# A change to a kernel

A Trainium2 kernel in Tile. Each change is traced through the code before it is run; then its result is given, and at the end why.

## The inputs

From the reference program:

~~~python
D_MODEL = 1024
BATCH = 1
SEQ = 2048
DEPTH = 1
DEC_BATCH = 8
DEC_SEQ = 8
PAST_LEN = 2048
PAGE_SIZE = 128
D_MIX = D_MODEL
A_WIDTH = D_MIX // 2
A_GROUPS = 4
A_GROUP_DIM = A_WIDTH // A_GROUPS
CHUNK = 128
B_WIDTH = D_MIX - A_WIDTH
B_HEADS = 8
B_HEAD_DIM = B_WIDTH // B_HEADS
ROT_DIM = B_HEAD_DIM // 4
ROPE_THETA = 500000.0
DILATED_CONFIGS = ((128, 1), (512, 4), (2048, 16))
WIN_MAX = 2048
MAX_DIL = 16
BAND = 128
EPS = 1e-6
IN_COLS = 3 * A_WIDTH + 4 * B_WIDTH
kernel_name = "hymba_gmlp_dilated_attn_step"
_drawn_inputs = setup_inputs
def setup_inputs(seed: int = 0) -> dict:
    key = jax.random.key(seed)
    ks = jax.random.split(key, 16)
    w_buf = min(WIN_MAX, PAST_LEN)
    nrm = jax.random.normal
    f32 = jnp.float32
    return {
        "x_prompt": nrm(ks[0], (BATCH, SEQ, D_MODEL), f32),
        "x_sample": nrm(ks[1], (DEC_BATCH, DEC_SEQ, D_MODEL), f32),
        "cache_k_win": nrm(ks[2], (DEC_BATCH, w_buf, B_HEADS, B_HEAD_DIM), f32),
        "cache_v_win": nrm(ks[3], (DEC_BATCH, w_buf, B_HEADS, B_HEAD_DIM), f32),
        "norm_g": 1.0 + 0.1 * nrm(ks[4], (D_MODEL,), f32),
        "w_in": nrm(ks[5], (D_MODEL, IN_COLS), f32) * D_MODEL ** -0.5,
        "ln_v_g": 1.0 + 0.1 * nrm(ks[6], (A_WIDTH,), f32),
        "ln_v_b": 0.1 * nrm(ks[7], (A_WIDTH,), f32),
        "w_spatial": 0.5 * nrm(ks[8], (A_GROUPS, CHUNK, CHUNK), f32) * CHUNK ** -0.5,
        "b_spatial": 1.0 + 0.1 * nrm(ks[9], (A_GROUPS, CHUNK), f32),
        "gn_a": 1.0 + 0.1 * nrm(ks[10], (A_WIDTH,), f32),
        "gn_b": 1.0 + 0.1 * nrm(ks[11], (B_WIDTH,), f32),
        "w_out": nrm(ks[12], (D_MIX, D_MODEL), f32) * D_MIX ** -0.5,
        "final_g": 1.0 + 0.1 * nrm(ks[13], (D_MODEL,), f32),
    }
def setup_inputs(seed=0):
    import zlib
    import numpy as np
    out = dict(_drawn_inputs(seed))
    spreads = {}
    factors = {}
    for name, (base, spread) in spreads.items():
        noise = np.random.default_rng([zlib.crc32(name.encode()), seed]).standard_normal(out[name].shape)
        drawn = base * np.exp(spread * noise) if base else spread * noise
        out[name] = __import__('jax').numpy.asarray(drawn.astype(out[name].dtype))
    for name, factor in factors.items():
        out[name] = (out[name] * factor).astype(out[name].dtype)
    return out
~~~

## The kernel

This version passes the check below. Parts that the changes do not touch are left out, as marked.

~~~python
import numpy as np
import concourse.bass as bass
import concourse.tile as tile
import concourse.bacc as bacc
from concourse import mybir
from concourse.bass_utils import run_bass_kernel_spmd
import concourse._compat as _compat
def _quiet(msg, *args, **kwargs):
    pass
_compat.warn_once_per_call_stack = _quiet
_compat.log.warn_once_per_call_stack = _quiet
dt = mybir.dt
F32, F32R, F16, BF16, I32 = dt.float32, dt.float32r, dt.float16, dt.bfloat16, dt.int32
AF = mybir.ActivationFunctionType
ALU = mybir.AluOpType
AX = mybir.AxisListType
PSUM = bass.MemoryType.PSUM
DRAM = bass.MemoryType.DRAM
P = 128
D = 1024
S = 2048
NT = S // P
H = 8
E = 64
W = 512
DB = 8
T = 8
PAST = 2048
EPS = 1e-6
GC = 0.044715
GS = 0.7978845608028654
NEG = -1e30
LN1024 = 6.931471805599453
VW = 2 * E + 1
XB = 4
HB = 4
CB = 1
PF = 2
XSC = 1024.0
EN = {'p': 'gpsimd', 'd': 'vector'}
E1N = 'pp'
E0N = 'pp'
DN = 'dp'
DL = 2
NS0 = 3
SLOT = 15
CHN = 1
PACE = (0, 1, 0)
GAP = 0
HQ = None
HK = ('g', 'q')
HV = ('g', 'k')
BH = ((0, ('w', 'q')), (1, ('r', 0)), (5, ('r', 1)))
PFIRST = 1
PNEXT = (1, 2)
WSC = 8192.0
MXB = 2
SPRI = 0
QS = (1, 1, 0, 0, 0)
NG = 2
GL = 5
NE = -8
WPRI = 0
KB = 2
SMB = 5
PB = 4
PTB = 10
DVELO = ()
VL = 3
TC = 600.0
PRE = 24000.0
LAG1 = 6
LAG3 = 100
SCHED = dict(schedule_with_timeline_sim=True)
# ... lines 75 to 79 left out
NK = 11
G = 2 * T * 4
def f32(ap):
    return ap.bitcast(F32)
class Filler:
    def __init__(self, gen, rate=1.0):
        self.gen = gen
        self.rate = rate
        self.owed = 0.0
        self.done = False
    def pull(self, cost):
        self.owed += cost * self.rate
        while self.owed > 0 and not self.done:
            try:
                self.owed -= next(self.gen)
            except StopIteration:
                self.done = True
    def drain(self):
        self.pull(1e12)
def kernel_body(tc, a):
    nc = tc.nc
    pe, act, dve, pool, sp = nc.tensor, nc.scalar, nc.vector, nc.gpsimd, nc.sync
    VQ, OQ, XQ, LQ, YQ = ((sp, act, pool)[i] for i in QS)
    cons = tc.alloc_tile_pool(name="cons", bufs=1)
    dram = tc.alloc_tile_pool(name="dram", bufs=1, space=DRAM)
    common = tc.alloc_tile_pool(name="common", bufs=3)
    wp = tc.alloc_tile_pool(name="wp", bufs=6)
    psP = tc.alloc_tile_pool(name="psP", bufs=2, space=PSUM)
    psT = tc.alloc_tile_pool(name="psT", bufs=2, space=PSUM)
    def const(pool_, name, shape, src, dtype=F32):
        t = pool_.tile(shape, dtype, name=name, bufs=1)
        sp.dma_start(t, src)
        return t
    ng = const(cons, "ng", [P, 8], a["ng"])
    powers = cons.tile([P, 2, 2], F32, name="powers")
    dve.memset(powers[:, 0], -0.5)
    dve.memset(powers[:, 1], 0.5)
    ones = cons.tile([P, P], F32, name="ones")
    dve.memset(ones, 1.0)
    ssa = cons.tile([P, NT + 1], F32, name="ssa")
    qsc = cons.tile([P, 3], F32, name="qsc")
    qsi = cons.tile([P, 5], F32, name="qsi")
    gc = cons.tile([P, 2], F32, name="gc")
    xd = dram.tile([NT, P, 16, P], F16, name="xd")
    xsd = dram.tile([P, 8, P], F16, name="xsd")
    qd = dram.tile([S, 4, 2 * P], F16, name="qd")
    kd = dram.tile([S, H, 3 * E], F16, name="kd")
    vd = dram.tile([4, S, 2 * VW], F16, name="vd")
    vd1 = dram.tile([S, 4, 2 * VW], F16, name="vd1")
    vsd = dram.tile([64, W], F32, name="vsd")
    hd = dram.tile([S + 64, W], F32, name="hd")
    brd = dram.tile([12, S, 2 * (E + 2)], F32, name="brd")
    def rsqrt(out, src, n):
        pool.tensor_tensor(out, src, powers[:out.shape[0], 0, 0:n], op=ALU.pow)
    def keep(i, token):
        tc.stamp_issue_order_token(i.ins, token)
        tc_last[0] = i.ins
    tc_last = [None]
    tc_prod = [None]
# ... lines 139 to 141 left out
    AFTER = mybir.DependencyInfo(mybir.DependencyClass.NoSync, mybir.DependencyReason.DATA)
    MM = 216.0
    def hold(ii, key):
        if key is not None:
            tc.add_manual_dep(ii.ins, small[key].name, AFTER, reason="behind a chain that others wait for")
    def pace(ii, what):
        if tc_prod[0] is not None and PACE[what]:
            tc.add_manual_dep(ii.ins, tc_prod[0].name, AFTER, reason="not ahead of its place among the products")
    def load_weights(src, gcol, name, ring=None, dves=(), pool_=wp, out_raws=None, held=None):
        sc = cons.tile([P, 6], F32, name=f"ws_{name}")
        gs = cons.tile([P, 2, 8], F32, name=f"wg_{name}")
        out = [None, None, sc]
        raws = out_raws if out_raws is not None else []
        def steps():
            for k in range(8):
                raw = ring(k) if ring else common.tile([P, W], F32, name="raw", tag="stg", bufs=8)
                raws.append(raw)
                pace(sp.dma_start(raw, src[k * P:(k + 1) * P]), 0)
                junk = common.tile([P, W], BF16, name="junk", tag="junk", bufs=2)
                if k in dves:
                    hold(dve.tensor_tensor_reduce(junk, raw, raw, 1.0, 0.0, op0=ALU.mult, op1=ALU.add,
                                                  accum_out=gs[:, 0, k:k + 1]), held)
                else:
                    pace(act.activation(junk, raw, AF.Square, accum_out=gs[:, 0, k:k + 1]), 1)
                yield 0.0
            dve.tensor_tensor(gs[:, 1], gcol, gcol, op=ALU.mult)
            dve.tensor_tensor(gs[:, 0], gs[:, 0], gs[:, 1], op=ALU.mult)
            dve.tensor_reduce(sc[:, 2:3], gs[:, 0], axis=AX.X, op=ALU.add)
            ps = psT.tile([P, W], F32, name="ps_w", tag="T")
            small["w", name] = pe.matmul(ps[:, 0:1], ones, sc[:, 2:3], start=True, stop=True).ins
            dve.tensor_scalar(sc[:, 3:4], ps[:, 0:1], 1e-30, None, op0=ALU.max)
            dve.tensor_scalar(sc.bitcast(I32)[:, 4:5], sc.bitcast(I32)[:, 3:4], 1, 0x7F800000,
                              op0=ALU.logical_shift_right, op1=ALU.bitwise_and)
            dve.tensor_scalar(sc[:, 1:2], sc[:, 4:5], 2.0 ** 63, None, op0=ALU.mult)
            dve.reciprocal(sc[:, 5:6], sc[:, 1:2])
            small["g", name] = dve.tensor_scalar(gs[:, 1], gcol, sc[:, 5:6], WSC, op0=ALU.mult, op1=ALU.mult).ins
            dve.tensor_scalar(sc[:, 0:1], sc[:, 1:2], 1.0 / (WSC * XSC), None, op0=ALU.mult)
            lo = out[1] = pool_.tile([P, 8, W], F16, name=f"wl_{name}", tag="w")
            hi = out[0] = pool_.tile([P, 8, W], F16, name=f"wh_{name}", tag="w")
            for k in range(8):
                ii = act.activation(hi[:, k], raws[k], AF.Copy, scale=gs[:, 1, k:k + 1])
                if k >= CHN:
                    hold(ii, ("lo", name, k - CHN))
                small["lo", name, k] = dve.scalar_tensor_tensor(lo[:, k], raws[k], gs[:, 1, k:k + 1], hi[:, k],
                                                                op0=ALU.mult, op1=ALU.subtract).ins
                yield 0.0
        return out, steps()
    def load_xT(t):
        xt = []
        for g in range(2):
            x = ph1.tile([P, 4, P], F32, name="xt", tag="x", bufs=XB)
            sp.dma_start(x, a["xT"][t][:, 4 * g:4 * g + 4])
            xt.append(x)
        return xt
    def parts(xh, t):
        if t < NT:
            return [(xh[:, k], xh[:, 8 + k]) for k in range(8)]
        return [(xh[:, k], None) for k in range(8)]
    def load_parts(t):
        xh = common.tile([P, 16, P], F16, name="xh", tag="xh", bufs=HB)
        if t < NT:
            XQ.dma_start(xh, xd[t])
        else:
            sp.dma_start(xh[:, 0:8], xsd)
        return parts(xh, t)
    def split_half(xh, x, rb, t, g, e1, e2):
        c = slice(4 * g, 4 * g + 4)
        n = P if t < NT else 64
        e1.tensor_tensor(x, x, rb[:, None, 0:n].to_broadcast([P, 4, n]), op=ALU.mult)
        hi, lo = (xh[:, c], xh[:, 8 + 4 * g:12 + 4 * g]) if t < NT else (xh[:, c, 0:64], xh[:, c, 64:128])
        act.activation(hi, x, AF.Copy)
        e2.tensor_tensor(lo, x, hi, op=ALU.subtract)
        if g == 1:
            sp.dma_start(xd[t] if t < NT else xsd, xh if t < NT else xh[:, 0:8])
    def product(hT, w, out, step=4):
        hi, lo = w[:2]
        n = 0
        for k, (hh, hl) in enumerate(hT):
            ops = [(hh, hi), (hh, lo)] + ([(hl, hi)] if hl is not None else [])
            for i, (l, r) in enumerate(ops):
                ii = pe.matmul(out, l, r[:, k], start=(k == 0 and i == 0), stop=(k == 7 and i == len(ops) - 1))
                if behind:
                    tc.add_manual_dep(ii.ins, behind.pop().name, AFTER, reason="products spread over the sample attention")
                tc_prod[0] = ii.ins
                if ticks[0] is not None:
                    ticks[0]()
                n += 1
                if n == step:
                    yield n * MM
                    n = 0
        yield n * MM
    def fold(ps, pool_, tag):
        z = pool_.tile([64, W], F32, name="z", tag=tag, bufs={"stg": 8, "g": MXB}.get(tag, 2))
        act.activation(z, ps[64:128], AF.Copy)
        dve.tensor_add(z, ps[0:64], z)
        return z
    c2 = tc.alloc_tile_pool(name="c2", bufs=1)
    mx_ = tc.alloc_tile_pool(name="mx", bufs=1)
    ph1 = tc.alloc_tile_pool(name="ph1", bufs=2)
    sam = tc.alloc_tile_pool(name="sam", bufs=2)
    samk = tc.alloc_tile_pool(name="samk", bufs=2, side="right")
    psA = tc.alloc_tile_pool(name="psA", bufs=1, space=PSUM)
    psR = tc.alloc_tile_pool(name="psR", bufs=2, space=PSUM)
    w_in = a["w_in"]
    ringed = []
    def wring(k):
        if k % 2 == 0:
            pool_, tag = ((samk, "kr"), (sam, "vr"))[k == 6]
            ringed.append(pool_.tile([P, 2, W], F32, name="raw", tag=tag, bufs=3))
        return ringed[-1][:, k % 2]
    x0 = sam.tile([P, 8, 64], F32, name="xt", tag="vr", bufs=3)
    sp.dma_start(x0, a["xsT"])
    x0 = [x0[:, 0:4], x0[:, 4:8]]
    ident = const(cons, "ident", [P, P], a["c_ident"])
    wq_raw = []
    wq, wq_s = load_weights(w_in[:, 3 * W:4 * W], ng, "q", None, (1, 3, 5, 7), out_raws=wq_raw)
    wk, wk_s = load_weights(w_in[:, 4 * W:5 * W], ng, "k", wring, (1, 3, 5, 7), held=HK)
    wv, wv_s = load_weights(w_in[:, 5 * W:6 * W], ng, "v", None, (1, 3, 5, 7), held=HV)
    WS = {0: wq, 1: wk, 2: wv}
    def power_scale(i):
        dve.tensor_scalar(qsi[:, i:i + 1], WS[i][2][:, 1:2], 1.0 / 512.0, None, op0=ALU.mult)
        dve.reciprocal(qsc[:, i:i + 1], qsi[:, i:i + 1])
    def rope(qk, cos, sin, rows):
        v = qk.rearrange("p (n e) -> p n e", e=E)[:, :, 0:16]
        n = v.shape[1]
        ta = ph1.tile([P, 16, 16], F32, name="ropa", tag="ropa", bufs=1)
        tb = ph1.tile([P, 16, 16], F32, name="ropb", tag="ropb", bufs=1)
        dve.tensor_tensor(ta[:rows, :n], v, cos[:, None, :].to_broadcast([rows, n, 16]), op=ALU.mult)
        dve.tensor_tensor(tb[:rows, :n], v, sin[:, None, :].to_broadcast([rows, n, 16]), op=ALU.mult)
        dve.tensor_add(v[:, :, 0:8], ta[:rows, :n, 0:8], tb[:rows, :n, 8:16])
        dve.tensor_add(v[:, :, 8:16], ta[:rows, :n, 8:16], tb[:rows, :n, 0:8])
    def row_scale(t, x):
        n = P if t < NT else 64
        sq = [ph1.tile([P, 4, P], F32, name="sq", tag="sq") for _ in range(2)]
        for s_, x_ in zip(sq, x):
            small["sq", t] = act.activation(s_[:, :, :n], x_, AF.Square).ins
        a_, b_ = (s_[:, :, :n] for s_ in sq)
        pool.tensor_tensor(a_, a_, b_, op=ALU.add)
        dve.tensor_add(b_[:, 0:2], a_[:, 0:2], a_[:, 2:4])
        dve.tensor_add(b_[:, 0], b_[:, 0], b_[:, 1])
        ps = psR.tile([P, W], F32, name="ps_r", tag="R")
        small["r", t] = pe.matmul(ps[:n, 0:1], b_[:, 0], ones[:, 0:1], start=True, stop=True).ins
        ss = ph1.tile([P, 2], F32, name="ss", tag="ss")
        dve.tensor_scalar(ss[:n, 0:1], ps[:n, 0:1], 1.0 / (D * XSC * XSC), EPS / (XSC * XSC), op0=ALU.mult, op1=ALU.add)
        rsqrt(ss[:n, 1:2], ss[:n, 0:1], 1)
        if t in (0, NT):
            rstd[t] = cons.tile([P, 1], F32, name=f"rstd{t}")[:n]
            dve.tensor_scalar(rstd[t], ss[:n, 1:2], 1.0 / XSC, None, op0=ALU.mult)
        dg = ph1.tile([P, P], F32, name="dg", tag="dg")
        dve.tensor_scalar(dg[:n, 0:n], ident[:n, 0:n], ss[:n, 1:2], None, op0=ALU.mult)
        ps = psR.tile([P, W], F32, name="ps_d", tag="R")
        small["d", t] = pe.matmul(ps[:, 0:n], ones[:n], dg[:n, 0:n], start=True, stop=True).ins
        rb = ph1.tile([P, P], F32, name="rb", tag="rb")
        act.activation(rb[:, 0:n], ps[:, 0:n], AF.Copy)
        return rb
    QK, VT, rstd = {}, {}, {}
    def rearr(dst, t):
        return dst.rearrange("(r a) h c -> a r (h c)", r=16)[8 * t:8 * t + 8]
    def after(t, i, ps, rs=None, held=None):
        rows = P if t < NT else 64
        if rs is None:
            rs = WS[i][2][:rows, 0:1]
        elif t == NT:
            ps = ps[:rows]
        if t == NT and i:
            ps = fold(ps, ph1, "vt")
        if i < 2:
            if i == 0:
                QK[t] = ph1.tile([P, 2 * W], F32, name="qk", tag="qk", bufs=3)
            qk = QK[t][:rows, i * W:(i + 1) * W]
            hold(act.activation(qk, ps[:rows], AF.Copy, scale=rs), held)
            if t == NT:
                rope(qk, srop[:, 0], srop[:, 1], rows)
                sample_operands(qk, i)
                if i:
                    sp.dma_start(a["k_new"], qk)
                return
            rope(qk, ropc[:, t], rops[:, t], rows)
            if i:
                sp.dma_start(a["k_win"][t * P:(t + 1) * P], qk)
            return
        vt = VT[t] = ph1.tile([P, W], F32, name="vt", tag="vt")
        act.activation(vt[:rows], ps[:rows], AF.Copy, scale=rs)
        if t == NT:
            sp.dma_start(vsd, vt[:rows])
            sp.dma_start(a["v_new"], vt[:rows])
            return
        sp.dma_start(a["v_win"][t * P:(t + 1) * P], vt)
    def halves(t, i):
        if i < 2:
            qk = QK[t][:, i * W:(i + 1) * W]
            q3 = qk.rearrange("p (h e) -> p h e", h=H)
            s = qsc[:, i:i + 1]
            if i == 0:
                st = ph1.tile([P, H, P], F16, name="q16", tag="q16")
                act.activation(st[:, :, 0:E], q3, AF.Copy, scale=s)
                dve.scalar_tensor_tensor(st[:, :, E:P], q3, s, st[:, :, 0:E], op0=ALU.mult, op1=ALU.subtract)
                sp.dma_start(qd[t * P:(t + 1) * P].rearrange("s g c -> s (g c)"), st.rearrange("p h c -> p (h c)"))
            else:
                st = ph1.tile([P, H, 3, E], F16, name="k16", tag="k16", bufs=KB)
                act.activation(st[:, :, 0:3:2], q3[:, :, None, :].to_broadcast([P, H, 2, E]), AF.Copy, scale=s)
                dve.scalar_tensor_tensor(st[:, :, 1], q3, s, st[:, :, 0], op0=ALU.mult, op1=ALU.subtract)
                sp.dma_start(rearr(kd, t), st.rearrange("p h x c -> p (h x c)"))
            return
        r0 = t * P
        vt = VT[t]
        vs = ph1.tile([P, H, VW], F16, name="vs", tag="vs")
        v3 = vt.rearrange("p (h e) -> p h e", h=H)
        act.activation(vs[:, :, 0:E], v3, AF.Copy, scale=qsc[:, 2:3])
        dve.memset(vs[:, :, E:E + 1], 1.0)
        dve.scalar_tensor_tensor(vs[:, :, E + 1:VW], v3, qsc[:, 2:3], vs[:, :, 0:E],
                                 op0=ALU.mult, op1=ALU.subtract)
        sp.dma_start(vd[:, r0:r0 + P].rearrange("g s x -> s g x"), vs.rearrange("p (g h) x -> p g (h x)", g=4))
        sp.dma_start(vd1[r0:r0 + P].rearrange("(r a) g x -> a r (g x)", a=8), vs.rearrange("p h x -> p (h x)"))
    ck, cv = a["cache_k"], a["cache_v"]
    opd = dram.tile([3, P, W], F32, name="opd")
    ops = {}
    def operand(pool_, i, load=False):
        o = ops[i] = pool_.tile([P, DB, 4, 2 * T] if i == 0 else [P, 4, P], F32, name=("qbd", "ktn")[i], bufs=1)
        flat = o.rearrange("p b j t -> p (b j t)") if i == 0 else o.rearrange("p j k -> p (j k)")
        if load:
            sp.dma_start(flat, opd[i])
        else:
            dve.memset(o, 0.0)
        return o, lambda: sp.dma_start(opd[i], flat)
    ott = cons.tile([P, 4, DB * T], F32, name="ott")
    def sample_operands(qk, i):
        ps = psT.tile([P, 4, DB * T], F32, name="ps_n", tag="T")
        for j in range(4):
            pe.transpose(ps[:, j], qk[:, j * P:(j + 1) * P], ident[:64, :64])
        o, store = operand(sam, i)
        if i:
# ... lines 374 to 380 left out
    NC = 5
    def cache_rows(c, b, g):
        if g < 4:
            return c[b].rearrange("(p r) c -> p (r c)", r=16)[:, 2 * g * W:(2 * g + 2) * W]
        first = c[b, PAST - 4 * P + 8:PAST - 4 * P + 9, 0:1]
        return bass.AP(tensor=c.tensor, offset=first.offset, ap=[[16 * W, 32], [2 * W, 4], [1, 2 * W]])
    done = []
    def pull_sample(fill, c, lag):
        with tc.high_priority(offset=SPRI):
            fill.pull(c)
        behind.clear()
        if len(done) > lag:
            behind.append(done[-1 - lag])
    class Sample:
        def __init__(self, sam, samk, pso, step):
            self.sam, self.samk, self.step = sam, samk, step
            self.mask = const(samk, "smask", [P, 10 + DB, T], a["c_smask"])
            self.ps = pso.tile([P, W], F32, name="ps_q", bufs=1)
            self.po = pso.tile([P, 4, 2 * T], F32, name="ps_o", bufs=1)
            self.raws = {"kr": {}, "vr": {}}
        def load(self, c, key, u):
            if u is None or u in self.raws[key]:
                return
            pool_ = self.samk if key == "kr" else self.sam
            r = self.raws[key][u] = pool_.tile([P, 2, W], F32, name=key, tag=key, bufs=3)
            sp.dma_start(r.rearrange("p n c -> p (n c)"), cache_rows(c, *u))
        def scores(self, b, g, kts, sm):
            o = (g // 2 % 2) * 4 + (g % 2) * 2
            for i in range(2 if g < NC - 1 else 3):
                for j in range(4):
                    c = (o + i) * G + j * 2 * T
                    k = kts[j // 2][:, j % 2, i * P:(i + 1) * P] if i < 2 else ops[1][:, j]
                    ii = pe.matmul(self.ps[:, c:c + 2 * T], k, ops[0][:, b, j], start=True, stop=True)
                    yield
            done.append(ii.ins)
            if g in (0, 2):
                return
# ... lines 418 to 423 left out
        def attend(self, b, sm):
            sam, po = self.sam, self.po
            mx = sam.tile([P, 3, G], F32, name="mx", tag="mx", bufs=3)
# ... lines 427 to 430 left out
            ps = psT.tile([P, W], F32, name="ps_x", tag="T")
            pe.transpose(ps[0:G, 0:P], mx[:, 0], ident)
            dve.tensor_reduce(mx[0:G, 2, 0:1], ps[0:G, 0:P], axis=AX.X, op=ALU.max)
            dve.tensor_scalar(mx[0:G, 1], ident[0:G, 0:G], mx[0:G, 2, 0:1], None, op0=ALU.mult)
# ... lines 435 to 437 left out
            ps = psT.tile([P, W], F32, name="ps_b", tag="T")
            pe.matmul(ps[:, 0:G], ones[0:G], mx[0:G, 1], start=True, stop=True)
            dve.tensor_tensor(sm, sm, ps[:, None, 0:G].to_broadcast([P, NK, G]), op=ALU.subtract)
            act.activation(sm, sm, AF.Exp, scale=0.125)
# ... lines 442 to 445 left out
            ps = psT.tile([P, W], F32, name="ps_n", tag="T")
            pe.matmul(ps[:, 0:G], ones, mx[:, 0], start=True, stop=True)
            dve.reciprocal(mx[:, 2], ps[:, 0:G])
            yield True
            zero = ops[1][:, 0, DB * T:]
            keep(pe.matmul(po.rearrange("p j c -> p (j c)"), self.raws["vr"][(b, 0)][:, 0, 0:P], zero,
                           start=True, stop=False), "v")
            for g in range(NC):
                vr = self.raws["vr"].pop((b, g))
                if g + 2 < NC:
                    self.load(cv, "vr", (b, g + 2))
                for i in range(2 if g < NC - 1 else 3):
                    for j in range(4):
                        v = (vr[:, i] if i < 2 else self.vn)[:, j * P:(j + 1) * P]
                        ii = pe.matmul(po[:, j], v, sm[:, 2 * g + i, j * 2 * T:(j + 1) * 2 * T],
                                       start=False, stop=(g == NC - 1 and i == 2 and j == 3))
                        keep(ii, "v")
                        yield
                done.append(ii.ins)
                if g + 1 < NC:
                    yield True
# ... lines 467 to 470 left out
        def stage(self, work):
            for end in work:
                yield self.step
                if end:
                    return
            self.active.remove(work)
        def batches(self, bs, keys_done=None):
            self.vn = self.sam.tile([P, W], F32, name="vn", bufs=1)
# ... lines 479 to 482 left out
            else:
                sp.dma_start(self.vn, opd[2])
            bs = list(bs)
            chunks = [(b, g) for b in bs for g in range(NC)]
            nxt = iter(chunks)
            late, self.active = [], []
            sms = {}
            for _ in range(2):
                self.load(ck, "kr", next(nxt, None))
            for b, g in chunks + [(None, g) for g in range(NC)]:
                if b is not None:
                    if g == 0:
                        sms[b] = self.sam.tile([P, NK, G], F32, name="sm", tag="sm", bufs=3)
                    kr = self.raws["kr"].pop((b, g))
                    self.load(ck, "kr", next(nxt, None))
                kts = []
                for x in range(2):
                    if b is not None:
                        ps = psT.tile([P, 2, 2 * P], F32, name="ps_k", tag="T")
                        for y in range(2):
                            for i in range(2):
                                j = 2 * x + y
                                pe.transpose(ps[:, y, i * P:(i + 1) * P], kr[:, i, j * P:(j + 1) * P], ident)
                                yield self.step
                        kt = self.samk.tile([P, 2, 2 * P], F32, name="kt", tag="ktt", bufs=4)
                        act.activation(kt, ps, AF.Copy)
                        kts.append(kt)
                    if x and late:
                        u = late.pop()
                        for _ in self.scores(*u):
                            yield self.step
                        if u[1] == NC - 1:
                            self.active.append(self.attend(u[0], sms.pop(u[0])))
                            if b is None and keys_done:
                                keys_done()
                    for work in list(self.active):
                        yield from self.stage(work)
                if b is not None:
                    late.append((b, g, kts, sms[b]))
            while self.active:
                yield from self.stage(self.active[0])
    def sample_out():
        ps = psT.tile([DB * T, 4, P], F32, name="ps_t", tag="T")
        for j in range(4):
            pe.transpose(ps[:, j], ott[:, j], ident)
        return ps.rearrange("p j c -> p (j c)")
    c2done = {}
    def mixer_consts():
        c2done["lng"] = const(c2, "lng", [P, W], a["ln_g"][None, :].to_broadcast([P, W]))
        c2done["lnb"] = const(c2, "lnb", [P, W], a["ln_b"][None, :].to_broadcast([P, W]))
        c2done["bsp"] = const(c2, "bsp", [P, 4], a["bs"])
        c2done["bss"] = const(c2, "bss", [64, 4], a["bss"])
        wt = c2.tile([P, 4, P], F32, name="wt")
        ws = mx_.tile([P, 4, P], F32, name="ws", tag="g", bufs=MXB)
        tril = mx_.tile([P, P], F32, name="tril", tag="va", bufs=MXB)
        sp.dma_start(tril, a["c_tril"])
        sp.dma_start(ws, a["wsT"])
        pool.tensor_tensor(wt, ws, tril[:, None, :].to_broadcast([P, 4, P]), op=ALU.mult)
        bd = c2.tile([64, 4, 64], F32, name="bd")
        b8 = mx_.tile([64, 4, T], F32, name="b8", tag="sc", bufs=2)
        sp.dma_start(b8, a["wsB"])
        bm = mx_.tile([64, DB, T], F32, name="bm", tag="u", bufs=MXB)
        sp.dma_start(bm, a["c_bdm"])
        for g in range(4):
            pool.tensor_tensor(bd[:, g].rearrange("p (b i) -> p b i", b=DB),
                               b8[:, g, None, :].to_broadcast([64, DB, T]), bm, op=ALU.mult)
        c2done["wt"], c2done["bd"] = wt, bd
    hT, xs = {}, {}
    def begin(t):
        xh = common.tile([P, 16, P], F16, name="xh", tag="xh", bufs=HB)
        hT[t] = parts(xh, t)
        return row_scale(t, xs[t]), xh
    def direct(t, behind_=()):
        n = P if t < NT else 64
        xg = []
        for g in range(2):
            x = samk.tile([P, 4, P], F32, name="xg", tag="ktt", bufs=4)
            c = slice(4 * g, 4 * g + 4)
            DENG[t < NT].tensor_tensor(x[:, :, 0:n], xs[t][g], ng[:, c, None].to_broadcast([P, 4, n]), op=ALU.mult)
            xg.append(x)
        ps = psP.tile([P, W], F32, name="ps_p", tag="P")
        for k in range(8):
            ii = pe.matmul(ps[:n], xg[k // 4][:, k % 4, 0:n], wq_raw[k], start=(k == 0), stop=(k == 7)).ins
            for k_, x in behind_:
                if k_ == k:
                    tc.add_manual_dep(ii, small[x].name, AFTER, reason="small products do not wait behind large ones")
        return ps
    E1, E0, DENG = (tuple(getattr(nc, EN[c]) for c in x) for x in (E1N, E0N, DN))
    rbh = {}
    def split(t, e1, e2):
        rb, xh = rbh[t]
        for g in range(2):
            split_half(xh, xs[t][g], rb, t, g, e1, e2)
    xs[NT] = x0
    for _ in range(8):
        next(wq_s)
    psd = {NT: direct(NT)}
    xs[0] = load_xT(0)
    xs[1] = load_xT(1)
    rbh[NT] = begin(NT)
    next(wq_s)
    rbh[0] = begin(0)
    rbh[1] = begin(1)
    psd[0] = direct(0, BH)
    for _ in wq_s:
        pass
    split(1, *E1)
    srop = const(ph1, "srop", [64, 2, 16], a["c_srop"])
    ropc = const(ph1, "ropc", [P, NT, 16], a["c_ropc"])
    rops = const(ph1, "rops", [P, NT, 16], a["c_rops"])
    for t in (NT, 0):
        after(t, 0, psd[t], rstd[t], HQ)
    for _ in range(8):
        next(wk_s)
    split(NT, dve, dve)
    for _ in wk_s:
        pass
    split(0, *E0)
    gn = const(cons, "gn", [P, 8], a["gn"])
    xs[2] = load_xT(2)
    for _ in wv_s:
        pass
    smp = Sample(sam, samk, psA, STEP1)
    fill = None
    def chunk(t, i, hooks={}, halve=True):
        ps = psP.tile([P, W], F32, name="ps_p", tag="P")
        for m, c in enumerate(product(hT[t], WS[i], ps)):
            if m in hooks:
                hooks[m]()
        after(t, i, ps)
        if t < NT and halve:
            halves(t, i)
    def prep(t):
        w_ = []
        if t >= NT:
            return [{}] * 3
        def h1():
            w_.extend(begin(t))
        def h2():
            split_half(w_[1], xs[t][0], w_[0], t, 0, *SPL)
        def h3():
            split_half(w_[1], xs[t][1], w_[0], t, 1, *SPL)
            if t + 1 < NT:
                xs[t + 1] = load_xT(t + 1)
        return [{1: h1}, {1: h2}, {3: h3}]
    SPL = (pool, dve)
    hk, hn = prep(2), prep(3)
    for i in range(3):
        power_scale(i)
        if i == 0:
            halves(0, 0)
            chunk(1, 0, hk[0])
            continue
        chunk(NT, i)
        chunk(0, i, hk[1] if i == 1 else hn[0])
        chunk(1, i, hk[2] if i == 1 else {**hn[1], **hn[2]})
    kq = []
    def keys_done():
        samk.release()
        kq.append(tc.alloc_tile_pool(name="kq", bufs=1, side="right"))
    mk = [const(c2, "mk1", [P, 2 * P], a["c_mask1"], BF16), const(c2, "mk4", [P, 2 * P], a["c_mask4"], BF16),
          const(c2, "mk16", [P, P], a["c_mask16"], BF16)]
    mixer_consts()
    fill = Filler(smp.batches(range(NB1), keys_done), RATE1)
    ticks[0] = lambda: pull_sample(fill, MM, LAG1)
    for t in range(2, NT - 2):
        hk = prep(t + 2)
        for i in range(3):
            chunk(t, i, hk[i])
    t = NT - 2
    pair_raw = []
    def ring1(k):
        if k < 6:
            return ph1.tile([P, W], F32, name="raw", tag="x" if k < 4 else "sq", bufs=XB if k < 4 else 2)
        if k == 6:
            pair_raw.append(ph1.tile([P, 2 * W], F32, name="qk", tag="qk", bufs=3))
        return pair_raw[-1][:, (k - 6) * W:(k - 5) * W]
    wva, va_s = load_weights(w_in[:, W:2 * W], ng, "va", ring1)
    wu, wu_s = load_weights(w_in[:, 0:W], ng, "u")
    wga, ga_s = load_weights(w_in[:, 2 * W:3 * W], ng, "ga", ring1)
    for _ in range(8):
        next(va_s)
    def mixed(*gens):
        for n, g in gens:
            for _ in range(n):
                yield next(g)
    for i in range(3):
        nw_s = (iter(()), mixed((8, va_s), (8, wu_s)), mixed((8, wu_s), (8, ga_s)))[i]
        def step():
            next(nw_s, None)
            next(nw_s, None)
            next(nw_s, None)
        for tt in (t, t + 1):
            chunk(tt, i, {m: step for m in range(1, 5)})
    ticks[0] = None
    fill.drain()
    behind.clear()
    done.clear()
    psR.release()
    psA.release()
    sam.release()
    ph1.release()
    at = tc.alloc_tile_pool(name="at", bufs=2)
    psS = tc.alloc_tile_pool(name="psS", bufs=2, space=PSUM)
    psO = tc.alloc_tile_pool(name="psO", bufs=2, space=PSUM)
    dve.tensor_tensor(qsi[:, 3:4], qsi[:, 0:1], qsi[:, 1:2], op=ALU.mult)
    dve.tensor_scalar(qsi[:, 3:4], qsi[:, 3:4], 0.125, None, op0=ALU.mult)
    mc = c2.tile([P, 8], F32, name="mc")
    for i, w_ in enumerate((wva, wu)):
        dve.tensor_scalar(mc[:, i:i + 1], w_[2][:, 0:1], GS * GC, None, op0=ALU.mult)
    dve.tensor_scalar(mc[:, 2:3], wva[2][:, 0:1], 0.5, None, op0=ALU.mult)
    dve.tensor_tensor(mc[:, 3:4], mc[:, 2:3], mc[:, 2:3], op=ALU.mult)
    BR = ((1, [(c, c + 1, c + 2, c + 3) for c in range(0, 16, 4)]),
          (4, [tuple((s, c) for s in range(4)) for c in range(4)]),
          (16, [(r, r + 1, r + 2, r + 3) for r in range(0, 16, 4)]))
    class Pair:
        def __init__(self, p):
            self.p = p
            pool_ = at if p % 2 else kq[0]
            self.q = pool_.tile([P, 2, S], F16, name="q", tag="q", bufs=1)
            self.k = pool_.tile([P, 2, 2, S], F16, name="k", tag="k", bufs=1)
            for h in range(2):
                for x in range(2):
                    sp.dma_start_transpose(self.k[:, h, x:x + 1], kd[:, 2 * p + h, x * E:x * E + P])
            sp.dma_start_transpose(self.q, qd[:, p])
            self.k4 = self.k.rearrange("p h x (r a) -> p h x r a", r=16)
    class Group:
        def __init__(self, pair, bi, gi, prev):
# ... lines 711 to 714 left out
            vt = self.vt = at.tile([P, 4, 2, VW], F16, name="vt2", tag="vt2", bufs=3)
# ... lines 716 to 743 left out
    class Sub:
# ... lines 745 to 759 left out
        def scores(self, x):
            g = self.g
            if x == 0:
                self.sms = []
                self.st = at.tile([P, 8], F32, name="st2", tag="st2", bufs=4)
            sm = at.tile([P, 2, 2, P], F32, name="sm2", tag="sm2", bufs=SMB)
            self.sms.append(sm)
            ps = psS.tile([P, 2, 2 * P], F32, name="ps_s2", tag="S")
            k4 = g.pair.k4
            outs = []
            for y in range(2):
# ... lines 771 to 792 left out
                outs.append((out, n))
                ii = pe.matmul(out, q, kv[0], start=True, stop=False)
                keep(ii, "s")
                if first_score:
                    tc.add_manual_dep(ii.ins, first_score.pop().name, AFTER, reason="products run while the keys load")
                keep(pe.matmul(out, q, kv[1], start=False, stop=True), "s")
            for y, (out, n) in enumerate(outs):
                u = 2 * x + y
# ... lines 801 to 806 left out
        def exps(self, x):
            for u in (2 * x, 2 * x + 1):
                sv = self.sms[x][:, u % 2, 0:self.nb[x]]
                act.activation(sv, sv, AF.Exp, bias=self.st[:, 4 + u:5 + u], scale=1.0)
        def halves(self, x):
            nb = self.nb[x]
            n = 2 * nb
            if x and self.g.d < 16:
                ps = psT.tile([P, 4, P], F32, name="ps_t2", tag="T")
                pT = at.tile([P, 8, P], F16, name="pT", tag="pT", bufs=PTB)
                for y in range(2):
                    for b in range(nb):
                        i = y * nb + b
                        pe.transpose(ps[:, i], self.sms[x][:, y, b], ident)
                        self.pts[(2 * x + y, b)] = (pT[:, i], pT[:, i + n])
                act.activation(pT[:, 0:n], ps[:, 0:n], AF.Copy)
                dve.tensor_tensor(pT[:, n:2 * n], ps[:, 0:n], pT[:, 0:n], op=ALU.subtract)
                return
            p16 = at.tile([P, 8, P], F16, name="p16", tag="p16", bufs=PB)
            pT = at.tile([P, 8, P], F16, name="pT", tag="pT", bufs=PTB)
            sv = self.sms[x][:, :, 0:nb]
            hi, lo = (p16[:, i * n:(i + 1) * n].rearrange("p (u b) k -> p u b k", b=nb) for i in range(2))
            act.activation(hi, sv, AF.Copy)
            (pool, dve)[x in DVELO].tensor_tensor(lo, sv, hi, op=ALU.subtract)
            sp.dma_start_transpose(pT[:, 0:2 * n], p16[:, 0:2 * n].rearrange("p n k -> p (n k)"))
            for y in range(2):
                for b in range(nb):
                    i = y * nb + b
                    self.pts[(2 * x + y, b)] = (pT[:, i], pT[:, i + n])
        def values(self):
            g = self.g
            po = psO.tile([P, 4, E + 1], F32, name="ps_o2", tag="O")
            for u in range(4):
                bl, j, prev = self.units[u]
                keys = [(g.vt, bl)] if prev is None else [prev, (g.vt, bl)]
                for b, (vv, vi) in enumerate(keys):
                    hi, lo = self.pts[(u, b)]
                    last = b == len(keys) - 1
                    keep(pe.matmul(po[:, u, 0:E + 1], hi, vv[:, vi, j, 0:E + 1], start=(b == 0), stop=False), "o")
                    keep(pe.matmul(po[:, u, 0:E], hi, vv[:, vi, j, E + 1:VW], start=False, stop=False), "o")
                    keep(pe.matmul(po[:, u, 0:E + 1], lo, vv[:, vi, j, 0:E + 1], start=False, stop=last), "o")
            if g.ob is None:
                g.ob = at.tile([P, 4, 2, E + 2], F32, name="ob", tag="ob", bufs=4)
# ... lines 850 to 854 left out
    def gelu2(ps, rows, i, name):
        g = mx_.tile([P, W], F32, name=name, tag=name, bufs=MXB)
        act.activation(g[:rows], ps[:rows], AF.Square, scale=w[i][2][:rows, 0:1])
        dve.scalar_tensor_tensor(g[:rows], g[:rows], 1.0 / GC, ps[:rows], op0=ALU.add, op1=ALU.mult)
        act.activation(g[:rows], g[:rows], AF.Tanh, scale=mc[:rows, i:i + 1])
        dve.scalar_tensor_tensor(g[:rows], g[:rows], 1.0, ps[:rows], op0=ALU.add, op1=ALU.mult)
        return g
    w = [wva, wu]
    wo = []
    def late(steps, n):
        with tc.high_priority(offset=WPRI):
            for _ in range(n):
                next(steps, None)
    def mixer_all():
# ... lines 869 to 875 left out
        def prod(n, i):
            ps = psP.tile([P, W], F32, name="ps_p", tag="P")
            yield from product(hs[n], w[i], ps)
            return fold(ps, mx_, "g") if order[n] == NT else ps
        def front(n):
            rows = P if order[n] < NT else 64
            sc = mx_.tile([P, 12], F32, name="sc", tag="sc", bufs=2)
# ... lines 883 to 885 left out
            st = mx_.tile([P, 6], F32, name="bst", tag="bst")
# ... lines 887 to 904 left out
        def back(n, va, u):
# ... lines 906 to 912 left out
            g = mx_.tile([P, W], F32, name="g", tag="g", bufs=MXB)
            act.activation(g[:rows], pg[:rows], AF.Tanh, scale=rh[:rows])
            dve.scalar_tensor_tensor(g[:rows], g[:rows], 1.0, pg[:rows], op0=ALU.add, op1=ALU.mult)
            pm = psP.tile([P, W], F32, name="ps_m", tag="P")
# ... lines 917 to 919 left out
            for i in range(4):
                pe.matmul(pm[:rows, i * P:(i + 1) * P], lw[:, i], va[:rows, i * P:(i + 1) * P],
                          start=True, stop=True)
            yield 4 * MM
# ... lines 924 to 939 left out
        dve.tensor_scalar(ruh, wu[2][:, 0:1], rh, 0.5, op0=ALU.mult, op1=ALU.mult)
        wo.extend(load_weights(a["w_out"][:, i * W:(i + 1) * W], gn, f"o{i}") for i in range(2))
        for n in range(2):
            yield from back(n, *first[n])
        for n in range(2, last + 1):
            yield from back(n, *(yield from front(n)))
    class Fin:
        def __init__(self, t):
            self.t = t
            self.rows = P if t < NT else 64
        def parts(self):
            self.h = load_parts(self.t)
        def load(self):
            t, rows = self.t, self.rows
            self.xn = p3.tile([P, D], F32, name="xn", tag="xn", bufs=3)
            LQ.dma_start(self.xn[:rows], a["x"][t * P:(t + 1) * P] if t < NT else a["xs"])
        def branches(self):
            t = self.t
            if t < NT:
                self.bt = p3.tile([P, 3, H, E + 2], F32, name="bt", tag="bt", bufs=2)
                LQ.dma_start(self.bt.rearrange("p i (g h) x -> p (i g) (h x)", g=4),
                             brd[:, t * P:(t + 1) * P].rearrange("i s x -> s i x"))
        def merge(self):
            t, rows = self.t, self.rows
            self.cat = p3.tile([P, D], F32, name="cat", tag="cat", bufs=2)
            LQ.dma_start(self.cat[:rows, 0:W], hd[t * P:t * P + rows])
            if t < NT:
                merge(self.bt, self.cat[:, W:D].rearrange("p (h e) -> p h e", h=H))
        def gate(self, pool_, bufs):
            t, rows = self.t, self.rows
            pg = psP.tile([P, W], F32, name="ps_p", tag="P")
            yield from product(self.h, w[3], pg)
            if t == NT:
                pg = fold(pg, common, "stg")
            g = self.g = pool_.tile([P, W], F32, name="g3", tag="g3", bufs=bufs)
            act.activation(g[:rows], pg[:rows], AF.Tanh, scale=gc[:rows, 0:1])
            dve.scalar_tensor_tensor(g[:rows], g[:rows], 1.0, pg[:rows], op0=ALU.add, op1=ALU.mult)
        def mix(self):
            t, rows, g = self.t, self.rows, self.g
            sc = self.sc = p3.tile([P, 8], F32, name="sc3", tag="sc3", bufs=4)
# ... lines 980 to 991 left out
            x = p3.tile([P, 2, D], F16, name="c16", tag="c16", bufs=CB)
# ... lines 993 to 1000 left out
        def transpose(self):
            cT = []
            for i in range(2 if self.t < NT else 1):
                cT.append(common.tile([P, 8, P], F16, name="cT", tag="stg", bufs=8))
                sp.dma_start_transpose(cT[i], self.c16[:, i])
            self.cT = [(cT[0][:, k], cT[1][:, k] if self.t < NT else None) for k in range(8)]
        def out(self, i):
            t, rows, sc = self.t, self.rows, self.sc
            c = slice(i * W, (i + 1) * W)
            ps = psY.tile([P, W], F32, name="ps_y", tag="Y")
# ... lines 1011 to 1015 left out
            junk = common.tile([P, W], BF16, name="junk", tag="junk", bufs=2)
# ... lines 1017 to 1037 left out
    def gates():
        dve.tensor_scalar(gc[:, 0:1], w[3][2][:, 0:1], 0.5, None, op0=ALU.mult)
        dve.tensor_tensor(gc[:, 1:2], gc[:, 0:1], qsi[:, 2:3], op=ALU.mult)
        fins[0].parts()
        fins[1].parts()
        for n in range(NG):
            fins[n + 2].parts()
            yield from fins[n].gate(wg[0], NG)
    def work():
        yield from mixer_all()
        yield from gates()
# ... lines 1049 to 1054 left out
    def all_subs():
        for p in range(4):
            for n, bi in enumerate((0, 1, 2) if p < 3 else (2, 1, 0)):
                prev = None
                for gi in range(4):
                    g = Group(pairs[p], bi, gi, prev)
                    if (n, gi) == PNEXT and p < 3:
                        pairs[p + 1] = Pair(p + 1)
                    for sg in range(2):
                        yield Sub(g, sg)
                    prev = g
    first_score = [tc_prod[0]]
    it = all_subs()
    NS = 96
    per = ((76 * NT + 52 + 24 * NG) * MM - PRE) / (NS - NE) / 3
    Q = []
    gb_s = None
    for i in range(-2, NS + VL):
# ... lines 1073 to 1076 left out
        if s1 is not None:
            for x in range(2):
                s1.scores(x)
            if s1.g.pair.p == 3 and not wg:
                kq[0].release()
                wg.append(tc.alloc_tile_pool(name="wg", bufs=2, side="right"))
                ww, gb_s = load_weights(w_in[:, 6 * W:7 * W], ng, "gb", None, (), wg[0])
                w.append(ww)
        if gb_s is not None:
# ... lines 1086 to 1088 left out
        for x in range(2):
            if s1 is not None:
                s1.exps(x)
            if s0 is not None:
                s0.halves(x)
            if x == 1 and sv is not None:
                sv.values()
# ... lines 1096 to 1102 left out
    p3 = tc.alloc_tile_pool(name="p3", bufs=2)
    sam3 = tc.alloc_tile_pool(name="sam3", bufs=2)
    psY = tc.alloc_tile_pool(name="psY", bufs=2, space=PSUM)
    psB = tc.alloc_tile_pool(name="psB", bufs=1, space=PSUM)
# ... lines 1107 to 1110 left out
    def merge(bt, out):
        den, m = bt[:, :, :, E], bt[:, :, :, E + 1]
        mm = p3.tile([P, H], F32, name="mm", tag="mm")
        f = p3.tile([P, 3, H], F32, name="f", tag="f")
# ... lines 1115 to 1118 left out
        dd = p3.tile([P, 3, H], F32, name="dd", tag="dd")
# ... lines 1120 to 1128 left out
    def run(gen):
        ticks[0] = lambda: pull_sample(fill, MM, LAG3)
        for _ in gen:
            pass
    N3 = len(fins)
    ahead = iter(range(NG, N3))
    def next_gate():
        n = next(ahead, None)
        if n is not None:
            if n + 2 < N3:
                fins[n + 2].parts()
            run(fins[n].gate(p3, GL + 1))
    def at_(stage, n):
        if n < N3:
            getattr(fins[n], stage)()
    def mix(n):
        if n < N3:
            if fins[n].t == NT:
                fill.drain()
            fins[n].mix()
            fins[n].transpose()
    def merged(n):
        if n < N3:
            fins[n].merge()
            at_("branches", n + 2)
# ... lines 1154 to 1180 left out
def _constants():
    f = np.float32
    inv = f(500000.0) ** (-np.arange(0, 16, 2, dtype=f) / f(16))
    def rope(pos):
        ang = pos.astype(f)[:, None] * inv[None, :].astype(f)
        c, s = np.cos(ang).astype(f), np.sin(ang).astype(f)
        return np.concatenate([c, c], 1), np.concatenate([s, -s], 1)
# ... lines 1188 to 1191 left out
    c, s = rope(np.tile(PAST + np.arange(T), DB))
    out["c_srop"] = np.ascontiguousarray(np.stack([c, s], 1))
    bf = dt.np(BF16) if hasattr(dt, "np") else None
    def band(order):
        q, k = np.arange(P)[:, None], np.concatenate([order - P, order])[None, :]
        dist = q - k
        return np.where((dist >= 0) & (dist <= P), 0.0, -3e38).astype(f)
# ... lines 1199 to 1219 left out
def _layout(v):
    c = np.ascontiguousarray
    xp, xs = v["x_prompt"].reshape(S, D), v["x_sample"].reshape(DB * T, D)
    return {
# ... lines 1224 to 1226 left out
        "cache_k": v["cache_k_win"].reshape(DB, PAST, W), "cache_v": v["cache_v_win"].reshape(DB, PAST, W),
        "ng": c(v["norm_g"].reshape(8, P).T),
        "gn": c(np.concatenate([v["gn_a"], v["gn_b"]]).reshape(8, P).T),
        "w_in": v["w_in"], "w_out": v["w_out"],
        "ln_g": v["ln_v_g"], "ln_b": v["ln_v_b"], "final_g": v["final_g"],
        "wsB": c(np.tile(v["w_spatial"][:, :T, :T].transpose(2, 0, 1), (DB, 1, 1))),
        "wsT": c(v["w_spatial"].transpose(2, 0, 1)),
        "bs": c(v["b_spatial"].T), "bss": c(np.tile(v["b_spatial"].T[:T], (DB, 1))),
    }
_INS = ("x_prompt", "x_sample", "cache_k_win", "cache_v_win", "norm_g", "w_in", "ln_v_g", "ln_v_b",
        "w_spatial", "b_spatial", "gn_a", "gn_b", "w_out", "final_g")
_OUTS = (("y_prompt", (S, D), (1, S, D)), ("y_sample", (DB * T, D), (DB, T, D)),
# ... lines 1239 to 1241 left out
def kernel(**inputs):
    nc = bacc.Bacc("TRN2", target_bir_lowering=False, num_devices=1)
    arrays = _layout({n: np.asarray(inputs[n]) for n in _INS})
    arrays.update(_constants())
    a = {n: nc.dram_tensor(n, v.shape, dt.from_np(v.dtype), kind="ExternalInput").ap()
         for n, v in arrays.items()}
    for n, shape, _ in _OUTS:
        a[n] = nc.dram_tensor(n, shape, F32, kind="ExternalOutput").ap()
    with tile.TileContext(nc, **SCHED) as tc:
        kernel_body(tc, a)
    r = run_bass_kernel_spmd(nc, [arrays], core_ids=[0])
    return tuple(np.asarray(r.results[0][n]).reshape(s) for n, _, s in _OUTS)
~~~

## The check

Each version is built for the chip and then run in the instruction-level simulator with its race detector on. The run must end, and the outputs must be finite and agree with the reference within bounds. A version can fail by a data race, a semaphore race, a deadlock, NaN or inf, wrong values, a read of memory that it has not written, or a refusal by the build. The simulator fills memory that was never written with NaN and refuses most reads of bytes that still belong to an earlier tile. Tile gives a tile its slot at its first write; tiles of one tag take their slots in the order in which the code first writes them, while other ready work may be reordered; a deadlock over slots is found when the kernel is built.

## Change 1, to the kernel above

~~~diff
--- before.py
+++ after.py
@@ -255,7 +255,8 @@
     ident = const(cons, "ident", [P, P], a["c_ident"])
     wq_raw = []
     wq, wq_s = load_weights(w_in[:, 3 * W:4 * W], ng, "q", None, (1, 3, 5, 7), out_raws=wq_raw)
-    wk, wk_s = load_weights(w_in[:, 4 * W:5 * W], ng, "k", wring, (1, 3, 5, 7), held=HK)
+    wk_raw = []
+    wk, wk_s = load_weights(w_in[:, 4 * W:5 * W], ng, "k", wring, (1, 3, 5, 7), held=HK, out_raws=wk_raw)
     wv, wv_s = load_weights(w_in[:, 5 * W:6 * W], ng, "v", None, (1, 3, 5, 7), held=HV)
     WS = {0: wq, 1: wk, 2: wv}
     def power_scale(i):
@@ -284,7 +285,7 @@
         ss = ph1.tile([P, 2], F32, name="ss", tag="ss")
         dve.tensor_scalar(ss[:n, 0:1], ps[:n, 0:1], 1.0 / (D * XSC * XSC), EPS / (XSC * XSC), op0=ALU.mult, op1=ALU.add)
         rsqrt(ss[:n, 1:2], ss[:n, 0:1], 1)
-        if t in (0, NT):
+        if t in (0, 1, NT):
             rstd[t] = cons.tile([P, 1], F32, name=f"rstd{t}")[:n]
             dve.tensor_scalar(rstd[t], ss[:n, 1:2], 1.0 / XSC, None, op0=ALU.mult)
         dg = ph1.tile([P, P], F32, name="dg", tag="dg")
@@ -552,17 +553,18 @@
         xh = common.tile([P, 16, P], F16, name="xh", tag="xh", bufs=HB)
         hT[t] = parts(xh, t)
         return row_scale(t, xs[t]), xh
-    def direct(t, behind_=()):
+    XG = {}
+    def direct(t, raws, behind_=()):
         n = P if t < NT else 64
-        xg = []
-        for g in range(2):
+        xg = XG.setdefault(t, [])
+        for g in range(0 if xg else 2):
             x = samk.tile([P, 4, P], F32, name="xg", tag="ktt", bufs=4)
             c = slice(4 * g, 4 * g + 4)
             DENG[t < NT].tensor_tensor(x[:, :, 0:n], xs[t][g], ng[:, c, None].to_broadcast([P, 4, n]), op=ALU.mult)
             xg.append(x)
         ps = psP.tile([P, W], F32, name="ps_p", tag="P")
         for k in range(8):
-            ii = pe.matmul(ps[:n], xg[k // 4][:, k % 4, 0:n], wq_raw[k], start=(k == 0), stop=(k == 7)).ins
+            ii = pe.matmul(ps[:n], xg[k // 4][:, k % 4, 0:n], raws[k], start=(k == 0), stop=(k == 7)).ins
             for k_, x in behind_:
                 if k_ == k:
                     tc.add_manual_dep(ii, small[x].name, AFTER, reason="small products do not wait behind large ones")
@@ -576,24 +578,27 @@
     xs[NT] = x0
     for _ in range(8):
         next(wq_s)
-    psd = {NT: direct(NT)}
+    psd = {NT: direct(NT, wq_raw)}
     xs[0] = load_xT(0)
     xs[1] = load_xT(1)
     rbh[NT] = begin(NT)
     next(wq_s)
     rbh[0] = begin(0)
     rbh[1] = begin(1)
-    psd[0] = direct(0, BH)
+    psd[0] = direct(0, wq_raw, BH)
     for _ in wq_s:
         pass
-    split(1, *E1)
     srop = const(ph1, "srop", [64, 2, 16], a["c_srop"])
     ropc = const(ph1, "ropc", [P, NT, 16], a["c_ropc"])
     rops = const(ph1, "rops", [P, NT, 16], a["c_rops"])
-    for t in (NT, 0):
+    after(NT, 0, psd[NT], rstd[NT], HQ)
+    psd[1] = direct(1, wq_raw)
+    split(1, *E1)
+    for t in (0, 1):
         after(t, 0, psd[t], rstd[t], HQ)
     for _ in range(8):
         next(wk_s)
+    after(0, 1, direct(0, wk_raw), rstd[0])
     split(NT, dve, dve)
     for _ in wk_s:
         pass
@@ -631,10 +636,15 @@
         power_scale(i)
         if i == 0:
             halves(0, 0)
-            chunk(1, 0, hk[0])
+            halves(1, 0)
+            hk[0][1]()
             continue
         chunk(NT, i)
-        chunk(0, i, hk[1] if i == 1 else hn[0])
+        if i == 1:
+            halves(0, 1)
+            hk[1][1]()
+        else:
+            chunk(0, i, hn[0])
         chunk(1, i, hk[2] if i == 1 else {**hn[1], **hn[2]})
     kq = []
     def keys_done():
~~~

### Trace

**Step 1. Inventory, in the diff's order.**
- `wk_raw` list passed as `out_raws` for weight "k", whose raws lie in `wring` tiles (samk "kr", sam "vr").
- `row_scale` makes `rstd[1]`: a `[P, 1]` F32 cons tile, plus one DVE write.
- `direct` takes `raws` and keeps its scaled inputs in `XG[t]` (samk tag "ktt", 4 slots).
- Prologue: new `direct(1, wq_raw)`, `after(1, 0)` and `direct(0, wk_raw)` with `after(0, 1)`. These use psP tag "P" (2 slots) and ph1 tag "qk" (3). `split(1)` moves later.
- First loop: `chunk(1, 0)` and `chunk(0, 1)` become `halves` plus direct hook calls.

**Step 2. Is `wk_raw` filled when it is read?** `raws = out_raws if out_raws is not None else []` keeps the empty list object. Each of the first eight steps does `raws.append(raw)` before its `yield 0.0`. Eight `next(wk_s)` therefore give entries 0 to 7 and issue eight DMAs, and only then does `direct(0, wk_raw)` run. Every entry is `ringed[-1][:, k % 2]`, a `[P, 512]` F32 view, the same shape and dtype as the "q" raws. Trips k=0,2,4 open three "kr" tiles; k=6 opens a "vr" tile beside `x0`, two of three slots. The later `Sample` loads that reuse these slots are written after both the matmuls and the hi/lo steps, so they have the new readers to wait for.

**Step 3. `rstd[1]`.** `begin(1)` calls `row_scale(1, ...)`, which now writes `rstd[1]` with n=128 before `after(1, 0, ..., rstd[1])` reads it. Its name `rstd1` is a tag of its own in cons. Growth is one small padded slot (the data is 4 bytes per partition). The pool total cannot be formed from the printed lines, and nothing printed shows the space to be exhausted.

**Step 4. The "ktt" slots.** `direct(NT)` writes tiles A, B; `direct(0)` writes C, D; `direct(1)` needs two more. A and B have as last readers the eight NT matmuls, which stand earlier. So tiles 5 and 6 take A and B. `direct(0, wk_raw)` finds `XG[0]` nonempty, so `range(0)` writes nothing and C, D are read again. Could something displace C and D first? The next "ktt" writer is `kt` in `Sample.batches`, pulled only once `fill` exists, far later. C and D stay whole for the second use.

**Step 5. Does `direct(1)` see unscaled x?** `split_half` overwrites x in place: `e1.tensor_tensor(x, x, rb...)`. Had `split(1)` stayed in its former place, `xg` would carry rstd twice. The diff puts `psd[1] = direct(1, wq_raw)` before `split(1, *E1)`. The reads by `xg` therefore precede the overwrite, and Tile tracks the WAR. Both are on gpsimd (`DENG[True]` from "dp", E1 from "pp"), with SBUF operands only. For tile 0, `XG[0]` was formed before `split(0, *E0)` too. `row_scale(1)` also read raw x already, in `begin(1)`.

**Step 6. PSUM tag "P".** The writers in order are NT, 0, 1, k0, then `chunk(NT, 1)`.
- Tile 3 needs NT's slot, whose reader is the ACT copy in `after(NT, 0)`; the diff hoists that above `direct(1)`. Leaving it in the old loop would have placed the reader after the new write.
- Tile 4 needs psd[0]'s slot, read by `after(0, 0)`, which comes earlier.
- Tile 5 takes psd[1]'s slot, read by `after(1, 0)`.

Each group starts with `start=(k == 0)` on k=0 and covers one `[P, 512]` F32 bank. By the Trainium skill's PSUM page, such a start clears the bits of that whole bank on the quadrants it writes; no other open group shares the bank, since each tile has one to itself.

**Step 7. "qk" slots.** `QK[NT]`, `QK[0]`, `QK[1]` fill three slots. `QK[1]` now comes earlier, but the fourth, `QK[2]`, still waits for `chunk(2, 0)`, after `chunk(NT, 1)` has finished with `QK[NT]`. The view `QK[0][:, W:2W]` is written by `after(0, 1)`; `QK[0]` was made at i=0. No fourth tile arrives early.

**Step 8. "stg" and the "q" raws.** `direct(1)` reads all eight after the hi/lo steps. The next "stg" writers are the eight wv raws in `for _ in wv_s`, later in the code. Does that close a wait cycle? `direct(1)` needs A/B, an old PSUM slot and x, all supplied by earlier code, so none depends on wv.

**Step 9. Values.** Matmul output is `(x*ng)^T` against raw w, summed over eight 128-row blocks; `after` multiplies by rstd. The product path multiplies by `WS[i][2][:, 0:1]`, which undoes WSC, XSC and the power of two. Both give the normalised projection. `rs is None` is false, so the product scale is skipped. For t=0 and 1 `rows` is 128, `fold` is skipped, rope uses `ropc[:, t]`, and `ropc`/`rops` are loaded above. `after(0, 1)` stores `k_win` rows 0 to 127. The removed product therefore loses no output.

**Step 10. The f16 halves.** At i=0, `power_scale(0)` precedes `halves(0, 0)` and `halves(1, 0)`, storing qd rows 0–127 and 128–255. At i=1, `power_scale(1)` precedes `halves(0, 1)`, which stores kd for tile 0. `chunk(1, 1)` still does tile 1's K, and `chunk(0, 2)`, `chunk(1, 2)` the V parts. Every qd, kd and vd block for tiles 0 and 1 is written once.

**Step 11. Hooks.** `prep` gives `[{1: h1}, {1: h2}, {3: h3}]`, so `hk[0][1]` and `hk[1][1]` exist. h1 fills `w_` before h2 reads it, and `chunk(1, 1, hk[2])` runs h3, which loads `xs[3]`. `hn[0]` then begins tile 3 inside `chunk(0, 2)`. The "xh" tag has four slots (NT, 0, 1, 2); the fifth, tile 3, needs NT's, last read by `chunk(NT, 2)` just before. For "x" (4 slots), `xs[2]` and `xs[3]` need the pairs of tiles 0 and 1, released by `split(0)` and `split(1)`. These fit.

**Step 12. Added order edges.** `direct(1)` and the second `direct(0)` pass `behind_=()`. `BH` stays on the first `direct(0)`, where `small["w","q"]`, `("r",0)`, `("r",1)` are set. HK and HV refer to completed generators. The first product is now in `chunk(NT, 1)`; `pace` before that still sees `tc_prod[0]` as None. Could a backward edge arise? Every named predecessor stands earlier in code, so no cycle forms among these edges.

**Step 13. Left-out code.** Part of `sample_operands`, and 139–141, are unseen; the verdict rests on the printed calls.

**Step 14. Weighing.** No fault was reached. The riskiest new access is the reuse of `XG[0]` against `wk_raw` after `direct(1)` has taken "ktt" slots; the freed NT pair and `range(0 if xg else 2)` close it. Next is raw x in `direct(1)`, closed by `split(1, *E1)` standing after it. Residual doubt is the small cons growth and build-time slot order. The forecast is that the version passes.

Verdict before the run: it passes the check (chance of passing: 89 in 100).

### Result

The version passed the check. It also gave the right result on a Trainium2 chip.

## Why change 1 passed

A near version produced NaN or inf:

~~~text
NonfiniteError: q16_508 has 3108 nonfinite elements, 4.742431640625%
~~~

From that version to this one:

~~~diff
--- before.py
+++ after.py
@@ -589,11 +589,12 @@
     for _ in wq_s:
         pass
-    split(1, *E1)
     srop = const(ph1, "srop", [64, 2, 16], a["c_srop"])
     ropc = const(ph1, "ropc", [P, NT, 16], a["c_ropc"])
     rops = const(ph1, "rops", [P, NT, 16], a["c_rops"])
-    for t in (NT, 0):
+    after(NT, 0, psd[NT], rstd[NT], HQ)
+    psd[1] = direct(1, wq_raw)
+    split(1, *E1)
+    for t in (0, 1):
         after(t, 0, psd[t], rstd[t], HQ)
-    after(1, 0, direct(1, wq_raw), rstd[1], HQ)
     for _ in range(8):
         next(wk_s)
~~~

The change could most easily have broken at tile 1's input, because `split_half` overwrites x in place: `e1.tensor_tensor(x, x, rb...)`. The passing order writes `psd[1] = direct(1, wq_raw)` before `split(1, *E1)`, so `xg` is built from raw x, and `after(1, 0)` multiplies by `rstd[1]` once.

In the near version `split(1, *E1)` stands first. By then x holds x·rb. The code forms rb from `ss` with `EPS / (XSC * XSC)` and the power -0.5, which gives 1024·rstd. `after` then multiplies by rstd again, so tile 1's q is about 1024·rstd times its true value, with rstd near 1.

`halves` scales by 512 over a power of two. With the drawn weights the sum of squares is about 517, so that power is 16 and the scale 32. The F16 value is then about 32768·q, which overflows above 65504, that is for |q| near 2 and beyond. About 4.6 % of a unit normal lies there. The message reports 3108 nonfinite, 4.742431640625 %, which is 3108 of 65536: exactly the hi half of `q16`, 128·8·64.

The rule comes from the code: a reader of raw x must be written before the in-place scaling. Tile orders accesses as written and cannot tell which value was meant.

The trace in hindsight. Step 5 decided it: it names the near version's placement and closes it with the order of `direct(1)` and `split(1)`. One of its phrases is false: "`xg` would carry rstd twice". `xg` would carry rb once, which is 1024·rstd; the second rstd comes from `after`. The trace thus missed the factor 1024 that turns a wrong value into F16 overflow.

The slot counts for "ktt", "P", "qk", "xh" and "x" recount correctly. The pass settles the doubts over cons space and build-time slot order. Step 13 left `sample_operands` and the omitted lines unguessed.

To carry over. When a new matmul path takes raw inputs that a later step scales in place, check that its read is written before that step, and that each scale factor is applied once, power-of-two factors included.
